# A change to a kernel

A Trainium2 kernel in raw Bass. Each change is traced through the code before it is run; then its result is given, and at the end why.

## The inputs

From the reference program:

~~~python
D_MODEL = 1024
BATCH = 1
SEQ = 1024
DEPTH = 1
GRID_W = 64
CTX_LEN = 256
EPS = 1e-6
HG_HEADS = 4
HG_DIM = 128
HG_WIDTH = HG_HEADS * HG_DIM
CHUNK = 32
ATT_HEADS = 8
ATT_KV_HEADS = 2
HEAD_DIM = 64
ATT_WIDTH = ATT_HEADS * HEAD_DIM
KV_WIDTH = ATT_KV_HEADS * HEAD_DIM
WINDOW = 128
BLOCK = 128
ROPE_THETA = 10000.0
D_FF = ((8 * D_MODEL + 3 * 256 - 1) // (3 * 256)) * 256
CTX_COLS = 3 * HG_WIDTH + 2 * KV_WIDTH
IN_COLS = CTX_COLS + 2 * HG_WIDTH + ATT_WIDTH + 2 * D_MODEL
_first_inputs = first_inputs
_narrow_inputs = first_inputs
N_GROUPS = 4
GROUP_W = D_MODEL // N_GROUPS
MIX_W = N_GROUPS * GROUP_W
SSD_HEAD_DIM = 64
SSD_HEADS = GROUP_W // SSD_HEAD_DIM
SSD_BC_GROUPS = 2
SSD_STATE = 128
SSD_CONV = 3
SSD_CHUNK = 128
SSD_XBC = GROUP_W + 2 * SSD_BC_GROUPS * SSD_STATE
SSD_IN = GROUP_W + SSD_XBC + 2 * SSD_HEADS
NA_HEAD_DIM = 64
NA_HEADS = GROUP_W // NA_HEAD_DIM
NA_KH = 8
NA_KW = 16
NA_QB = 16
NA_KSPAN = 32
NA_IN = 3 * GROUP_W
ML_HEAD_DIM = 64
def setup_inputs(seed=0):
    out = dict(first_inputs(seed))
    for name, value in second_inputs(seed + 1).items():
        if name != "x":
            out[name + "_2"] = value
    return out
def setup_inputs(seed=0):
    import zlib
    import numpy as np
    out = dict(_drawn_inputs(seed))
    spreads = {}
    factors = {'ctx': 3.575,
     'hgrn_lb_logits': 3.073,
     'q_norm_w': 8.0,
     'k_norm_w': 8.0,
     'attn_sinks': 5.25}
    for name, (base, spread) in spreads.items():
        noise = np.random.default_rng([zlib.crc32(name.encode()), seed]).standard_normal(out[name].shape)
        drawn = base * np.exp(spread * noise) if base else spread * noise
        out[name] = jnp.asarray(drawn.astype(out[name].dtype))
    for name, factor in factors.items():
        out[name] = (out[name] * factor).astype(out[name].dtype)
    return out
~~~

## The kernel

This version passes the check below. Parts that the changes do not touch are left out, as marked.

~~~python
import math
from contextlib import ExitStack
import numpy as np
import concourse.bass as bass
from concourse import mybir
F32 = mybir.dt.float32
F32R = mybir.dt.float32r
I32 = mybir.dt.int32
ALU = mybir.AluOpType
ACT = mybir.ActivationFunctionType
AX = mybir.AxisListType
P = 128
# ... lines 13 to 17 left out
HALF = 512
# ... lines 19 to 24 left out
for _name, _w in (
# ... lines 26 to 28 left out
    ("ib", 1), ("fb", 1), ("ml_g", 256), ("hcw", 18), ("hcb", 6), ("hb1", 1), ("hb2", 1), ("hfreq", 2),
# ... lines 30 to 102 left out
        self.big, self.at, self.end = big, at, end
# ... lines 104 to 132 left out
class Program:
# ... lines 134 to 148 left out
        self.ps = ctx.enter_context(nc.psum_tensor("banks", [P, 8, HALF], F32))
# ... lines 150 to 170 left out
        self.vch = self.sem("vector_step")
# ... lines 172 to 199 left out
        at = {n: M_F + 4096 + 2048 * i for i, n in enumerate((
            "b11_low", "b21_low", "b11_high", "b21_high", "b11", "b21", "b12", "t2", "b22", "t3", "b22_high", "b12_high", "b12_low", "b22_low"))}
        raw = {n: self.plain(f"block_{n}", at[n], 4 * HALF)(4, HALF) for n in ("b11", "b21", "b12", "b22", "t2", "t3")}
        raw["t1"], raw["t4"] = raw["b11"], raw["b21"]
        parts = {n: self.rounded(f"block_{n}", at[n], 4 * HALF)(4, HALF) for n in (
            "b11_low", "b21_low", "b11_high", "b21_high", "b22_high", "b12_high", "b12_low", "b22_low")}
# ... lines 206 to 228 left out
    def rounded(self, name, at, n=KT * T):
# ... lines 230 to 237 left out
    def col(self, name, i=0, n=1, parts=P):
        at = PP[name][0] + i
        return self.pp[0:parts, at:at + n]
    def param(self, name, parts=P):
        at, w = PP[name]
# ... lines 243 to 250 left out
        for engine in ("tensor", "scalar", "vector"):
# ... lines 252 to 280 left out
        for engine in ("sync", "tensor", "gpsimd", "vector", "scalar"):
# ... lines 282 to 320 left out
def linear_fm(pg, name, w, ktiles, act, n_tiles, spans, evac, engine, per_group=2, first=None):
# ... lines 322 to 376 left out
    pg.stage(name=name, sync=sync, tensor=tensor, **{engine: read})
# ... lines 378 to 403 left out
    pg.stage(name=name, sync=sync, tensor=tensor, **{engine: read})
# ... lines 405 to 438 left out
        self.pg, self.squares, self.rs = pg, squares, rs
# ... lines 440 to 447 left out
        self.pg.achain(e)(e.activation(v, bank, ACT.Ln, bias=self.pg.eps[:, 0:1], scale=1.0 / D))
        e.activation(v, v, ACT.Exp, scale=-0.5).then_inc(self.rt.sem, 1)
class SplitNorm:
    def __init__(self, pg, scale, shift, high, low, y, rs=None, kept=None):
        self.pg, self.scale, self.shift, self.high, self.low, self.y, self.kept = pg, scale, shift, high, low, y, kept
# ... lines 453 to 482 left out
def linear_split(pg, name, w, evac, act=None, first=None, early=None):
# ... lines 484 to 501 left out
    pg.squares = squares = Squares(pg, [(2 * (i // fills) + t, s) for i, (t, s) in enumerate(place)])
# ... lines 503 to 576 left out
            weights(1)
            early.take(e, 6, early.banks[0])
            early.take(e, 7, early.banks[1])
        if act is not None:
            tiles(4, KT)
        if early is None:
            weights(1)
        for g in range(NG):
            if g + 2 < NG:
                weights(g + 2)
            for q in range(fills):
                i = fills * g + q
                if i == NG * fills - 2:
                    squares.roots.root(e, 0, sum_bank)
                if i == NG * fills - 1:
                    squares.ahead.first_rounded(e, 0, 6)
                e.wait_ge(pg.ps_free, f0 + i + 1)
                squares.square(e, i)
                if i in (NG * fills - 4, NG * fills - 3):
                    squares.ahead.first_weights_high(e, i - (NG * fills - 4))
        squares.ahead.first_rounded(e, 6, KT)
    def vector(e):
        def weights(g):
            if early is not None and not late(g):
                act_split.wait(e, KT)
            for n, c in enumerate(parts(g)):
                high.wait(e, g + 2 if g else n + 1)
                e.tensor_tensor(low_of(g)[:, g % 2, c], pg.slots[(g0 + g) % 2][:, c], SH[:, g % 2, c].bitcast(F32),
                                ALU.subtract).then_inc(split.sem, 1)
        def tiles(a, b):
            for i, k in enumerate(order[a:b], a):
                act_high.wait(e, i + 1)
                e.tensor_tensor(HL[:, k, :], act[:, k, :], HH[:, k, :].bitcast(F32), ALU.subtract).then_inc(act_split.sem, 1)
        if act is not None:
            tiles(0, 4)
        if early is not None:
            act_split.wait(e, 4)
        weights(0)
        if early is not None:
            weights(1)
        elif act is not None:
            tiles(4, KT)
        if early is None:
            weights(1)
        if first:
            first(e)
        if early is not None:
            early.add(e)
            tiles(4, KT)
        e.wait_ge(pg.ps_free, f0)
        for g in range(NG):
            for q in range(fills):
                t, s = place[fills * g + q]
                f = f0 + fills * g + q
                e.wait_ge(pg.ps_full, f + 1)
                evac(e, 2 * g + t, s, pg.ps[:, f % 8, :], (s * HALF, (s + 1) * HALF)).then_inc(pg.ps_free, 1)
                i = fills * g + q
                squares.add(e, i)
                if i in (NG * fills - 4, NG * fills - 3):
                    squares.ahead.first_weights_low(e, i - (NG * fills - 4))
                if i == NG * fills - 2:
                    squares.ahead.first_scaled(e, 0, 6)
            if g + 2 < NG:
                weights(g + 2)
        squares.ahead.first_scaled(e, 6, KT)
    squares.raw_free = lambda e: split.wait(e, NG + 1)
    pg.stage(name=name, sync=sync, tensor=tensor, scalar=scalar, vector=vector)
def filter_network(pg, xs):
    pg.rn_all = pg.perm_left(2 * 256)
    rn = pg.rn_all.rearrange("p (o x) -> p o x", o=2)
    pg.filter_sum, pg.filter_diff = (pg.scratch_dram(f"filter_{n}", P, NCH, 512) for n in ("sum", "diff"))
    win = Mem(pg.big, M_B1 + 6144, M_W1)(NCH, 256)
    m = Mem(pg.big, M_W1 + KT * TC, M_ROOTS)
    feats, e1, e2, e3 = (m(T) for _ in range(4))
    w1, w2, w3 = m(64), m(64), m(1024)
    HT, scr = m(2, 1024), m(2, 1024)
    SUM, DIFF = (v.rearrange("p (a b) -> p a b", a=2) for v in (e2, e3))
    tables, windows = pg.sem("filter_tables_loaded"), pg.sem("filter_window_loaded")
    a_rd, r_rd, s_rd, f_rd, f_cp = (pg.sem(f"hy_{n}") for n in ("layer", "angle", "sine", "filter", "filter_windowed"))
    sq_rd, ss_rd, rt_rd = (pg.shared_sem(f"norm_{n}", c) for n, c in (("squares", NCH), ("sums", NCH), ("roots", 1)))
# ... lines 657 to 663 stand in the diff
        e.dma_start(win, pg.d["hy_window"]).then_inc(windows, 16)
    def sync_store(e):
        for c in range(NCH):
            e.wait_ge(d_rd, c + 1)
            e.dma_start(pg.filter_sum[:, c, :], SUM[:, c % 2, :]).then_inc(stored[c % 2], 16)
            e.dma_start(pg.filter_diff[:, c, :], DIFF[:, c % 2, :]).then_inc(stored[c % 2], 16)
# ... lines 670 to 683 stand in the diff
            if c < NCH:
                if c >= 2:
                    e.wait_ge(f_cp, c - 1)
                for s in range(2):
                    mm = e.matmul(pg.ps[:, filter_bank(c) + s, :], e1[r64, c * P:(c + 1) * P], w3[r64, s * HALF:(s + 1) * HALF],
                                  start=True, stop=True)
                mm.then_inc(f_rd, 1)
            if c:
                sq_rd.wait(e, c)
                for o in range(2):
                    for d in range(2):
                        mm = e.matmul(pg.ps[:, 6 + o, 0:256], pg.ones, scr[:, (c - 1) % 2, 512 * o + 256 * d:512 * o + 256 * d + 256],
                                      start=(c == 1 and d == 0), stop=(c == NCH and d == 1))
                mm.then_inc(ss_rd.sem, 1)
            if c % 2:
# ... lines 699 to 706 stand in the diff
            if c >= 2:
                ss_rd.wait(e, c - 1)
            e.activation(scr[:, c % 2, :], HT[:, c % 2, :], ACT.Square).then_inc(sq_rd.sem, 1)
            yield 3
        xs.roots(e)
        ss_rd.wait(e, NCH)
        e.activation(rn, pg.ps[:, 6:8, 0:256], ACT.Sqrt, bias=pg.eps[:, 0:1]).then_inc(rt_rd.sem, 1)
# ... lines 714 to 728 stand in the diff
                e.wait_ge(f_rd, c + 1)
                if c >= 2:
                    e.wait_ge(d_rd, c - 1)
                for s in range(2):
                    ins = e.tensor_tensor(HT[:, c % 2, s * HALF:(s + 1) * HALF].rearrange("p (d x) -> p d x", d=2),
                                          pg.ps[:, filter_bank(c) + s, :].rearrange("p (d x) -> p d x", d=2),
                                          win[:, c:c + 1, :].to_broadcast([P, 2, 256]), ALU.mult)
                ins.then_inc(f_cp, 1)
            if c:
                n = c - 1
                sq_rd.wait(e, n + 1)
                if n >= 2:
                    e.wait_ge(stored[n % 2], 32 * (n // 2))
                v = HT[:, n % 2, :].rearrange("p (o d x) -> p o d x", o=2, d=2)
                if n == 0:
                    ch(e.memset(v[0:1, :, 1, :], 0.0))
                ch(e.tensor_tensor(wide(SUM[:, n % 2, :]), v[:, :, 0, :], v[:, :, 1, :], ALU.add))
                e.tensor_tensor(wide(DIFF[:, n % 2, :]), v[:, :, 0, :], v[:, :, 1, :], ALU.subtract).then_inc(d_rd, 1)
            if c % 2:
                yield 1
    def vector_after(e):
        rt_rd.wait(e, 1)
        pg.vchain(e)(e.reciprocal(rn, rn))
    pg.filter_after = vector_after
    def vector_stored(e):
        for n in range(2):
            e.wait_ge(stored[n], 16 * NCH)
    return {"stored": vector_stored, "sync_load": sync_load, "sync_store": sync_store, "tensor": tensor, "scalar": scalar, "vector": vector}
class InputSquares:
    def __init__(self, pg):
        self.pg = pg
        x, ctx = pg.x, pg.ctx_raw
        self.tiles = [(s, k, x[:, k, s * HALF:(s + 1) * HALF]) for s in range(2) for k in range(KT)] + [(2, k, ctx[:, k, :]) for k in range(KT)]
        m = Mem(pg.big, M_ROOTS, M_END - 4 * D)
        rs, buf = m(TA), m(HALF)
        self.rs = [rs[:, 0:HALF], rs[:, HALF:T], rs[:, T:TA]]
        self.sums = [pg.spare[:, 0, 0:HALF], pg.spare[:, 0, HALF:T], pg.spare[:, 1, 0:TC]]
        self.buf = [buf, pg.spare[:, 1, TC:TC + HALF]]
        self.squared, self.added = pg.sem("input_squares"), pg.shared_sem("norm_added", 3 * (KT - 1)).sem
        self.summed, self.logs = pg.sem("input_sums"), pg.shared_sem("norm_logs", 3).sem
    def adds_below(self, i):
        return i - -(-i // KT)
    def scalar(self, e):
        e.wait_ge(self.pg.x_loaded, 32)
        for i, (s, k, v) in enumerate(self.tiles):
            a = self.adds_below(i)
            if k and a >= 2:
                e.wait_ge(self.added, a - 1)
            dst = self.buf[a % 2][:, 0:v.shape[-1]] if k else self.sums[s]
            e.activation(dst, v, ACT.Square).then_inc(self.squared, 1)
            yield
    def pool(self, e):
        for i, (s, k, v) in enumerate(self.tiles):
            a = self.adds_below(i)
            if k:
                e.wait_ge(self.squared, i + 1)
                if a:
                    e.wait_ge(self.added, a)
                e.tensor_tensor(self.sums[s], self.sums[s], self.buf[a % 2][:, 0:v.shape[-1]], ALU.add).then_inc(self.added, 1)
    def tensor(self, e):
        e.wait_ge(self.added, 3 * (KT - 1))
        e.wait_ge(self.squared, 3 * KT)
        for s in range(2):
            e.matmul(self.pg.ps[:, 4 + s, :], self.pg.ones, self.sums[s], start=True, stop=True).then_inc(self.summed, 1)
        e.wait_ge(self.logs, 1)
        e.matmul(self.pg.ps[:, 4, 0:TC], self.pg.ones, self.sums[2], start=True, stop=True).then_inc(self.summed, 1)
    def roots(self, e):
        for s in range(3):
            e.wait_ge(self.summed, s + 1)
            w = self.rs[s].shape[-1]
            e.activation(self.rs[s], self.pg.ps[:, 4 + s % 2, 0:w], ACT.Ln, bias=self.pg.eps[:, 0:1], scale=1.0 / D).then_inc(self.logs, 1)
        e.wait_ge(self.logs, 3)
        for s in range(3):
            e.activation(self.rs[s], self.rs[s], ACT.Exp, scale=-0.5)
def modulation_first(pg):
    ng = MOD_FIRST // 2
    f0 = pg.fill
    pg.fill += ng
    m = Mem(pg.big, M_H, M_W1)
    slots, rows = m(ng, 2 * KT * P), m(2 * ng, D)
# ... lines 809 to 837 left out
    pg.input_squares = xs = InputSquares(pg)
# ... lines 839 to 863 left out
    pg.stage(name="modulation_1", sync=in_turn(filt["sync_load"], sync, filt["sync_store"]), tensor=weave(filt["tensor"], tensor),
             gpsimd=xs.pool, scalar=in_turn(lb_exps, weave(filt["scalar"], scalar)),
             vector=in_turn(lb_terms, weave(filt["vector"], vector), lb_bounds, filt["stored"]))
# ... lines 867 to 870 left out
        self.pg, self.gain = pg, gain
# ... lines 872 to 874 left out
        self.bank = pg.ps[:, 6, :]
# ... lines 876 to 882 left out
        pg, squares = self.pg, self.pg.squares
# ... lines 884 to 890 left out
        pg, squares = self.pg, self.pg.squares
# ... lines 892 to 898 left out
        pg = self.pg
# ... lines 900 to 903 left out
        pg.stage(name=name, sync=sync)
        return 16 * len(self.PIECES)
def setup(pg):
    pg.cond_ready = pg.sem("cond_ready")
    const = pg.sem("constants_set")
    pg.x_loaded = pg.sem("x_loaded")
    pg.ctx_raw = Mem(pg.big, M_W1, M_END)(KT, TC)
# ... lines 911 to 916 left out
        ch = pg.vchain(e)
# ... lines 918 to 926 left out
    pg.stage(name="setup", gpsimd=pool, vector=vector, scalar=scalar, tensor=tensor)
    modulation_first(pg)
def bounds(pg):
    pg.lb = pg.perm_left(8)
    pg.one_minus_lb = pg.perm_left(8)
# ... lines 932 to 940 left out
        ch = pg.vchain(e)
# ... lines 942 to 953 left out
        ch = pg.vchain(e)
# ... lines 955 to 962 left out
def modulation_rest(pg, part, at=None):
# ... lines 964 to 997 left out
def window_attention(pg):
# ... lines 999 to 1006 left out
    S = mx_(4, 641)
# ... lines 1008 to 1012 left out
    pg.hgrn_v, pg.v_kept = pg.scratch_dram("hgrn_values", 4, P, TA // P, P), pg.sem("hgrn_values_stored")
    yat = Mem(pg.big, M_YAT, M_YHG)(4, T)
    pg.yat = yat
# ... lines 1016 to 1057 left out
    pg.stage(name="attention_q", sync=q_sync, tensor=q_tensor)
# ... lines 1059 to 1141 left out
    def p_vector(e):
        ch = pg.vchain(e)
        modulations = mod_steps(e)
        ch(e.tensor_scalar(stat[:, 0, 0:1], pg.col("q_norm"), 0.125, None, ALU.mult))
# ... lines 1146 to 1151 left out
        def scale(t):
# ... lines 1153 to 1155 left out
            e.scalar_tensor_tensor(out=v, in0=v, scalar=stat[:, 0, 0:1] if t < 4 else pg.col("k_norm"),
# ... lines 1157 to 1169 left out
    pg.stage(name="attention_rotate", sync=v_sync, gpsimd=in_turn(pool, mod_pool), scalar=p_scalar,
             tensor=weave(p_tensor, v_tensor), vector=p_vector)
# ... lines 1172 to 1233 left out
    def vector(e):
        ch = pg.vchain(e)
        for p in range(N // 2):
            for i in (2 * p, 2 * p + 1):
# ... lines 1238 to 1246 left out
                e.tensor_scalar(nm[:, i:i + 1], mx[:, i:i + 1], pg.col("sink", h), -1.0, ALU.max,
# ... lines 1248 to 1252 left out
    pg.core_at = core_at = pg.at()
    def gpsimd(e):
# ... lines 1255 to 1257 left out
        for i in range(N):
# ... lines 1259 to 1262 left out
            e.tensor_copy(S[:, i % 4, 640:641], pg.col("sink", h)).then_inc(sinks, 1)
# ... lines 1264 to 1288 left out
    pg.stage(name="attention", tensor=tensor, vector=vector, gpsimd=gpsimd, scalar=scalar)
# ... lines 1290 to 1292 left out
        self.pg, self.f0 = pg, f0
# ... lines 1294 to 1324 left out
        at = self.slot(i)
# ... lines 1326 to 1331 left out
        self.pg, self.ring = pg, ring
# ... lines 1333 to 1338 left out
        pg, (i, s) = self.pg, divmod(p, 2)
# ... lines 1340 to 1343 left out
        bank = pg.ps[:, self.bank(p), :]
        e.matmul(bank, w_hi, pg.h1_high[k][:, a:b], start=(k == 0), stop=False)
        e.matmul(bank, w_hi, pg.h1_low[:, k, a:b], start=False, stop=False)
        mm = e.matmul(bank, w_lo, pg.h1_high[k][:, a:b], start=False, stop=(k == KT - 1))
# ... lines 1348 to 1359 left out
def hgrn(pg):
# ... lines 1361 to 1377 left out
    S = m(16, P)
# ... lines 1379 to 1389 left out
    pg.merge_ring = ring = MergeRing(pg, f0)
    pg.merge_gates = mg = MergeGates(pg, ring)
    (f_rd, l_rd, c_rd, n_rd, e_rd, q_rd, t_rd, k_cp, u_rd, s_rd, sc_rd, sm_rd, o_rd, o_cp,
# ... lines 1393 to 1399 left out
    pg.branches_dram = pg.scratch_dram("branch_inputs", KT, P, T)
    pg.branches_kept = pg.sem("branch_inputs_stored")
    pg.heads_kept = [pg.shared_sem("head_outputs_stored_0", 32), Signal(pg.loaded, 32)]
    pg.hgrn_done = done
# ... lines 1404 to 1447 left out
    def tensor(e):
# ... lines 1449 to 1503 left out
        def chunks(h):
            e.wait_ge(v_loaded[h % 2], 16 * (h // 2 + 1))
            e.wait_ge(q_rd, 2 * h + 2)
            for s in range(STEPS):
# ... lines 1508 to 1514 left out
                if 1 <= s <= 2 * NT:
# ... lines 1516 to 1520 left out
                    if E:
                        e.wait_ge(s_rd, E)
# ... lines 1523 to 1537 left out
                if s >= 2:
# ... lines 1539 to 1541 left out
                    if k >= 2:
                        L = 16 * h + u - 4
                        e.wait_ge(sm_rd, L + 1)
                        e.wait_ge(s_rd, 20 * h + u + 1)
# ... lines 1546 to 1664 left out
    def vector(e):
        ch = pg.vchain(e)
# ... lines 1667 to 1678 left out
        def gated(h):
            y_turned.wait(e, h + 1)
            for s in range(2):
                half = slice(s * HALF, (s + 1) * HALF)
                g = G[:, h % 2, half]
                ins = e.scalar_tensor_tensor(out=g, in0=pg.ps[:, s, :], scalar=pg.col("hg_norm"), in1=g,
# ... lines 1685 to 1700 left out
        for h in range(HEADS):
# ... lines 1702 to 1727 left out
            for s in range(2 * NT + 1):
                if s < 2 * NT:
# ... lines 1730 to 1735 left out
                    if E:
                        e.wait_ge(s_rd, E)
                    for n in range(4):
# ... lines 1739 to 1746 left out
                        else:
                            ins.then_inc(s_rd, 1)
# ... lines 1749 to 1773 left out
    pg.stage(name="hgrn", gpsimd=pool, sync=sync, tensor=tensor, scalar=scalar, vector=vector)
# ... lines 1775 to 1790 left out
    pg.merge_ring_0_used = lambda e: ring.used(e, ring.ALL - 3)
    pg.merge_full = lambda e: ring.used(e, ring.ALL - 1)
# ... lines 1793 to 1907 left out
    pg.stage(name="merge", gpsimd=pool, tensor=tensor, scalar=scalar, vector=vector)
# ... lines 1909 to 1932 left out
        self.pg, self.w, self.scale, self.shift, self.hidden, self.x_kept = pg, w_gu, scale, shift, hidden, x_kept
# ... lines 1934 to 2042 left out
        at = 4 * (n - DIRECT)
# ... lines 2044 to 2052 left out
        pg = self.pg
# ... lines 2054 to 2073 left out
        pg = self.pg
# ... lines 2075 to 2083 left out
        pg = self.pg
# ... lines 2085 to 2118 left out
        bank = self.bank(n, i)
# ... lines 2120 to 2182 left out
        pg = self.pg
# ... lines 2184 to 2211 left out
        at = 4 * (n // 2)
# ... lines 2213 to 2222 left out
        pg = self.pg
# ... lines 2224 to 2236 left out
        pg = self.pg
# ... lines 2238 to 2248 left out
        pg = self.pg
# ... lines 2250 to 2260 left out
        pg = self.pg
# ... lines 2262 to 2314 left out
        pg = self.pg
# ... lines 2316 to 2380 left out
def ffn(pg, name, w_gu, w_down, gate, scale, shift, mod=None, spill=None):
# ... lines 2382 to 2385 left out
    pg.squares = squares = Squares(pg, [(i % KT, i // KT) for i in range(2 * KT)])
# ... lines 2387 to 2533 left out
    pg.stage(name=name, sync=sync, gpsimd=pool, tensor=tensor, scalar=scalar, vector=vector)
# ... lines 2535 to 2541 left out
    pg.squares = squares = Squares(pg, [(t, 0) for t in range(KT)] + [(t, 1) for t in (*top_tiles, *low_tiles)])
# ... lines 2543 to 2801 left out
    pg.stage(name=name, sync=sync, gpsimd=pool, tensor=tensor, scalar=scalar, vector=vector)
    pg.together(name, 2)
def block_1(pg):
    pg.x_kept, pg.kept = pg.scratch_dram("x_kept", P, KT, T), [pg.sem(f"x_kept_{s}") for s in range(2)]
# ... lines 2806 to 2813 left out
NCH = T // C2
TWO_SPANS = [(0, HALF), (HALF, T)]
HY_F = 33
TURN_HI = 6.28125
TURN_LO = 2.0 * math.pi - TURN_HI
ROUND = 1.5 * 2.0 ** 23
# ... lines 2820 to 2853 left out
        ch(e.scalar_tensor_tensor(out=v, in0=v, scalar=0.0, in1=a3, op0=ALU.max, op1=ALU.add))
# ... lines 2855 to 2868 left out
def convolve(pg, e, ch, u, out, w, b, tile):
    n = 6
    ch(e.tensor_scalar(out, u[:, 1:T + 1], pg.col(w, n + tile), pg.col(b, tile), ALU.mult, ALU.add))
    ch(e.scalar_tensor_tensor(out=out, in0=u[:, 0:T], scalar=pg.col(w, tile), in1=out, op0=ALU.mult, op1=ALU.add))
    return e.scalar_tensor_tensor(out=out, in0=u[:, 2:T + 2], scalar=pg.col(w, 2 * n + tile), in1=out,
# ... lines 2874 to 2911 left out
class Projections:
# ... lines 2913 to 3061 left out
    def scalar(self, e, a, b):
# ... lines 3063 to 3065 left out
        for p in range(a, b):
# ... lines 3067 to 3077 left out
            if name == "rows":
                e.activation(m.DTr[:, half], bank[0:64], ACT.Identity, bias=pg.col("dt_bias", parts=64))
# ... lines 3080 to 3092 left out
            if p == 3:
                self.sp.scalar_exp(e)
                e.activation(m.small[0:64, 0:1], pg.col("a_log", parts=64), ACT.Exp).then_inc(self.decay, 1)
# ... lines 3096 to 3188 left out
def ssd(pg, m):
# ... lines 3190 to 3246 left out
    w_rd, u_rd, s_rd = (pg.shared_sem(f"chunk_{n}", len(order)) for n in ("weighted", "updates", "states"))
    def tensor(e):
        for n, (s, d, c) in enumerate(order):
            w_rd.wait(e, n + 1)
            if n >= 2:
                s_rd.wait(e, n - 1)
# ... lines 3253 to 3257 left out
    def vector(e):
# ... lines 3259 to 3261 left out
        for n in range(len(order) + 2):
# ... lines 3263 to 3267 left out
            if n >= 2:
# ... lines 3269 to 3274 left out
                e.tensor_tensor(ST[:, d, nx, :], ST[:, d, nx, :], pg.ps[:, n % 2, 0:256], ALU.add).then_inc(s_rd.sem, 1)
                s_rd.wait(e, n - 1)
# ... lines 3277 to 3373 left out
def neighbourhood(pg, proj):
# ... lines 3375 to 3508 left out
    def vector(e):
# ... lines 3510 to 3512 left out
        for t in range(2):
            ch(e.scalar_tensor_tensor(out=y[:, 2 + t, :], in0=y[:, 2 + t, :], scalar=pg.col("na_g", t), in1=rr,
                                      op0=ALU.mult, op1=ALU.mult))
    return [attention, {"name": "na_norm", "tensor": tensor, "vector": vector, "scalar": scalar}], pool
def mlstm(pg, proj):
# ... lines 3518 to 3576 left out
    def vector(e):
# ... lines 3578 to 3581 left out
        ch(e.tensor_scalar(NB, NB, pg.col("fb", parts=64), -1.0, ALU.add, ALU.mult))
        ch(e.tensor_scalar(LI, LI, pg.col("ib", parts=64), None, ALU.add))
# ... lines 3584 to 3674 left out
    w_rd, u_rd, s_rd = (pg.shared_sem(f"chunk_{n}", len(order)) for n in ("weighted", "updates", "states"))
    def tensor(e):
        for n, (s, d, c) in enumerate(order):
            w_rd.wait(e, n + 1)
            if n >= 2:
                s_rd.wait(e, n - 1)
# ... lines 3681 to 3685 left out
    def vector(e):
# ... lines 3687 to 3689 left out
        for n in range(len(order) + 2):
# ... lines 3691 to 3695 left out
            if n >= 2:
# ... lines 3697 to 3704 left out
                ins.then_inc(s_rd.sem, 1)
                s_rd.wait(e, n - 1)
# ... lines 3707 to 3823 left out
class Hyena:
# ... lines 3825 to 3924 left out
    def conv_vector(self, e):
# ... lines 3926 to 3930 left out
        for t in range(6):
            out = self.XC[:, t, :]
            e.wait_ge(self.middle_tap, t + 1)
            ch(e.scalar_tensor_tensor(out=out, in0=U[:, t, 0:T], scalar=pg.col("hcw", t), in1=out, op0=ALU.mult, op1=ALU.add))
            e.scalar_tensor_tensor(out=out, in0=U[:, t, 2:T + 2], scalar=pg.col("hcw", 12 + t), in1=out, op0=ALU.mult,
# ... lines 3936 to 3954 left out
    def conv_scalar(self, e):
        pg = self.pg
        e.wait_ge(self.u_loaded, 16)
        for t in range(6):
            e.activation(self.XC[:, t, :], self.U[:, t, 1:T + 1], ACT.Identity, bias=pg.col("hcb", t),
                         scale=pg.col("hcw", 6 + t)).then_inc(self.middle_tap, 1)
# ... lines 3961 to 4155 left out
def block_2(pg):
# ... lines 4157 to 4251 left out
    pg.last_norm = LastNorm(pg, lambda k: pg.col("final_g", k))
    pg.stored = pg.sem("output_stored")
    pg.stored_all = pg.last_norm.stage("norm_final", pg.stored)
def block_2_layout(l0, o, gu):
# ... lines 4256 to 4287 left out
    bands = (HY_F - 1) // 2
    tt = np.linspace(0.0, 1.0, T, dtype=f)
    ff = np.linspace(1e-4, bands - 1, bands, dtype=f)
    ang = (f(2.0 * math.pi) * (np.arange(T, dtype=f) / f(T))[:, None] * ff[None]).astype(f)
# ... lines 4292 to 4294 left out
    deltas = np.abs(np.linspace(math.log(1e-2) / 1.5, math.log(1e-2) / 0.3, 256, dtype=f))
    o["hy_window"] = np.exp(-tt[:, None] * deltas[None]).astype(f)[order].reshape(NCH, P, 256).transpose(1, 0, 2)
    turns = (order[:, None] * n[None, 0:T // 2]) % (2 * T) * (np.pi / T)
# ... lines 4298 to 4383 left out
def lay_out(i):
# ... lines 4385 to 4443 left out
    put("hb1", column(np.concatenate([l0["hy_b1_2"], pad])))
    put("hb2", column(np.concatenate([l0["hy_b2_2"], pad])))
    put("hfreq", column(np.stack([np.concatenate([l0["hy_freq_2"][n], pad]) for n in range(2)])))
# ... lines 4447 to 4462 left out
~~~

## The check

Each version is built for the chip and then run in the instruction-level simulator with its race detector on. The run must end, and the outputs must be finite and agree with the reference within bounds. A version can fail by a data race, a semaphore race, a deadlock, NaN or inf, wrong values, a read of memory that it has not written, or a refusal by the build. The simulator fills memory that was never written with NaN and refuses most reads of bytes that still belong to an earlier tile.

## Change 1, to the kernel above

~~~diff
--- before.py
+++ after.py
@@ -657,7 +657,7 @@
     d_rd, stored = pg.sem("hy_sum_and_difference"), [pg.sem(f"hy_filter_stored_{n}") for n in range(2)]
     r64 = slice(0, 64)
     wide = lambda v: v.rearrange("p (o x) -> p o x", o=2)
-    filter_bank = lambda c: 2 + 2 * ((c + 1) % 2)
+    filter_bank = lambda c: 2 + 2 * (c % 2)
     def sync_load(e):
         for dst, src in ((feats[0:HY_F], "hy_feats"), (w1[0:HY_F], "hy_w1"), (w2[0:64], "hy_w2"), (w3[0:64], "hy_w3")):
             e.dma_start(dst, pg.d[src]).then_inc(tables, 16)
@@ -670,14 +670,14 @@
     def tensor(e):
         e.wait_ge(tables, 64)
         for layer in range(2):
-            if layer:
-                e.wait_ge(s_rd, 1)
             for s in range(2):
-                mm = e.matmul(pg.ps[0:64, 4 + s, :], w1[0:HY_F] if layer == 0 else w2[r64],
-                              (feats[0:HY_F] if layer == 0 else e1[r64])[:, s * HALF:(s + 1) * HALF], start=True, stop=True)
-            mm.then_inc(a_rd, 1)
-        e.wait_ge(s_rd, 2)
+                if layer:
+                    e.wait_ge(s_rd, s + 1)
+                e.matmul(pg.ps[0:64, 4 + s, :], w1[0:HY_F] if layer == 0 else w2[r64],
+                         (feats[0:HY_F] if layer == 0 else e1[r64])[:, s * HALF:(s + 1) * HALF], start=True, stop=True).then_inc(a_rd, 1)
         for c in range(NCH + 1):
+            if c < 2:
+                e.wait_ge(s_rd, 3 + c)
             if c == NCH:
                 e.wait_ge(f_cp, NCH)
                 xs.tensor(e)
@@ -699,8 +699,10 @@
                 yield 1
     def scalar(e):
         for layer in range(2):
-            e.wait_ge(r_rd, layer + 1)
-            e.activation(e1[r64], e2[r64], ACT.Sin).then_inc(s_rd, 1)
+            for s in range(2):
+                at = slice(s * HALF, (s + 1) * HALF)
+                e.wait_ge(r_rd, 2 * layer + s + 1)
+                e.activation(e1[r64][:, at], e2[r64][:, at], ACT.Sin).then_inc(s_rd, 1)
         yield 1
         for c in range(NCH):
             e.wait_ge(f_cp, c + 1)
@@ -714,15 +716,17 @@
     def vector(e):
         ch = pg.vchain(e)
         for layer in range(2):
-            e.wait_ge(a_rd, layer + 1)
-            x, k = e2[r64], e3[r64]
-            ch(e.tensor_scalar(x, pg.ps[r64, 4:6, :].rearrange("p a b -> p (a b)"), pg.col("hb1" if layer == 0 else "hb2", parts=64),
-                               pg.col("hfreq", layer, parts=64), ALU.add, ALU.mult))
-            ch(e.tensor_scalar(k, x, 1.0 / (2.0 * math.pi), ROUND, ALU.mult, ALU.add))
-            ch(e.tensor_scalar(k, k, -ROUND, None, ALU.add))
-            ch(e.scalar_tensor_tensor(out=x, in0=k, scalar=-TURN_HI, in1=x, op0=ALU.mult, op1=ALU.add))
-            ch(e.scalar_tensor_tensor(out=x, in0=k, scalar=-TURN_LO, in1=x, op0=ALU.mult, op1=ALU.add))
-            e.tensor_scalar(x, x, 3.1415925, -3.1415925, ALU.min, ALU.max).then_inc(r_rd, 1)
+            for s in range(2):
+                at = slice(s * HALF, (s + 1) * HALF)
+                e.wait_ge(a_rd, 2 * layer + s + 1)
+                x, k = e2[r64][:, at], e3[r64][:, at]
+                ch(e.tensor_scalar(x, pg.ps[r64, 4 + s, :], pg.col("hb1" if layer == 0 else "hb2", parts=64),
+                                   pg.col("hfreq", layer, parts=64), ALU.add, ALU.mult))
+                ch(e.tensor_scalar(k, x, 1.0 / (2.0 * math.pi), ROUND, ALU.mult, ALU.add))
+                ch(e.tensor_scalar(k, k, -ROUND, None, ALU.add))
+                ch(e.scalar_tensor_tensor(out=x, in0=k, scalar=-TURN_HI, in1=x, op0=ALU.mult, op1=ALU.add))
+                ch(e.scalar_tensor_tensor(out=x, in0=k, scalar=-TURN_LO, in1=x, op0=ALU.mult, op1=ALU.add))
+                e.tensor_scalar(x, x, 3.1415925, -3.1415925, ALU.min, ALU.max).then_inc(r_rd, 1)
         e.wait_ge(windows, 16)
         for c in range(NCH + 1):
             if c < NCH:
~~~

### Trace

1. Hunks in order.
   - `filter_bank`: even `c` now takes PSUM banks 2,3 and odd `c` takes banks 4,5. These were the other way round.
   - `tensor`: `a_rd` is incremented per 512-column half. Layer 1 waits `s_rd` per half. The wait `s_rd` 2 becomes `s_rd` 3 at `c` 0 and 4 at `c` 1. Touches `w1`, `w2`, `feats`, `e1`, banks 4 and 5.
   - `scalar`: each `Sin` is split into two halves of `e2` and `e1`. Waits on `r_rd`, increments `s_rd`.
   - `vector`: the angle reduction is split into halves of `e2` and `e3`, reading one bank each. Waits on `a_rd`, increments `r_rd`.

2. Counts by hand. The tensor queue gives `a_rd` 1, 2 for layer 0 and 3, 4 for layer 1. Vector waits `2 * layer + s + 1`, which is 1, 2, 3, 4. Vector gives `r_rd` 1 to 4 and scalar waits 1 to 4. Scalar gives `s_rd` 1 to 4 and tensor waits 1, 2 (layer 1), then 3, 4. Each semaphore has one incrementing engine among the printed lines. Its increments come in that engine's queue order: the Trainium skill states that matmuls complete in program order and that Scalar and Vector queues are strict FIFO. A threshold therefore names one instruction.

3. Can the waits form a cycle? Matmul (0,0) and (0,1) wait only for `tables` 64, from four loads of 16. Vector then produces `r_rd` 1, scalar `s_rd` 1, tensor (1,0), `a_rd` 3. The second half runs likewise: `r_rd` 2, `s_rd` 2, (1,1), `a_rd` 4. Vector issues (0,1) before waiting `a_rd` 3, and `a_rd` 2 needs nothing from it. Scalar issues all four `Sin` before its first `yield 1`, so no woven instruction sits between them. Every wait points to an earlier step of the chain; no cycle.

4. Does matmul (1,0) overwrite bank 4 while vector still reads it? It waits `s_rd` 1. That follows `r_rd` 1, which is the last of the first half's vector operations. The PSUM read is the first of these and is passed through `ch`. The body of `vchain` is left out, but FIFO order already puts that read before the increment. Bank 5 is guarded alike by `s_rd` 2. While (1,0) writes bank 4, vector may read bank 5 for layer 0. Those are different banks, which the Trainium skill's PSUM page says run clean, so there is no collision.

5. Can scalar overwrite `e1` before layer 1 reads it? Layer 1 half 0 waits `r_rd` 3, which follows `a_rd` 3, the completion of (1,0) that read `e1[r64][:, 0:512]`. Half 1 uses `r_rd` 4 and `a_rd` 4 for columns 512 to 1023. Each matmul reads only its own half. Since each layer is a contraction over 64 partitions with columns independent, half-wise work gives the same numbers.

6. Can vector overwrite `e2` while `Sin` reads it? Layer 1 half 0 first writes `x` after `a_rd` 3. That matmul waited `s_rd` 1, the completion of the `Sin` reading `e2` half 0. Half 1 goes through `a_rd` 4 and `s_rd` 2. `e3` halves belong to vector alone here, and the producers that the next operation reads are passed through `ch` as before. The last `tensor_scalar` of a half carries only `r_rd`. The next instruction is the other half's first, which reads a PSUM bank and writes different columns, so it does not depend on it. After (1,1), vector goes to `HT`, also different bytes.

7. `e1` for the filter matmuls. At `c` 0 columns 0 to 127 are read with `s_rd` 3 reached, that is, layer 1 half 0. Scalar may still be writing columns 512 to 1023, which are disjoint. At `c` 1 the wait is 4. At `c` 2 and 3 the columns reach 511; `c` 4 starts at 512, and `s_rd` 4 was already met at `c` 1. With T 1024 and columns `c * P`, the last is `c` 7 at 896 to 1023, so `NCH` is 8. No column is read in its layer-1 form too early.

8. Banks for the filter loop. Question: at `c` 0, is vector still on layer 1 half 1? Yes, possibly, but it reads bank 5 while tensor writes 2 and 3. Under the old map `c` 0 would have written bank 5 during that read, so the swap of the parity is needed. At `c` 1, banks 4 and 5 are written after `s_rd` 4, so both layer-1 reads are over. `c` 2 writes 2,3 after `f_cp` 1, the copy of `c` 0. `c` 3 writes 4,5 after `f_cp` 2. `c` 7 writes 4,5 after `f_cp` 6, which covers `c` 5. Reader and writer both call the same `filter_bank(c)`.

9. The tail. `c` 7 now ends in 4,5, the banks of `xs.tensor`. At `c == NCH` the code does `e.wait_ge(f_cp, NCH)` first, so vector's read of `c` 7 is complete before `InputSquares` writes there. Banks 6,7 carry the sums and do not move. The banks of the modulation fills and of the setup stage are left out. The filter's set is still 2 to 5, and its first touch of 2,3 moves only from `c` 1 to `c` 0, both ahead of the first yield in the printed lines.

10. `SUM` and `DIFF` lie over `e2` and `e3`. The first write is at vector `c` 1 for `n` 0, columns 0 to 511 on all partitions. Could a `Sin` still read `e2`? Vector first waits `f_rd` 2, whose matmul followed `s_rd` 4, so all four `Sin` are finished. At `c` 0 vector writes only `HT`. That closes it without relying on scalar's later waits.

11. Operands. `pg.ps[r64, 4 + s, :]` is 64 by 512 in one bank, matching `x` of 64 by 512. The two pointer scalars keep their dtype and 64 partitions. Partition starts are 0 throughout. Each matmul still writes 512 fp32, one bank, with `start=True, stop=True`. Slicing `e1[r64][:, at]` yields a plain column slice, and the name `at` is local in both functions. `mm` is no longer set in the layer loop, but each later `mm.then_inc` follows an assignment in its own block, for instance the filter loop before `f_rd`. No memory is added.

12. Forecast: no fault was found. The riskiest new access is the `c` 0 filter matmul running beside the second half's angle and sine. It is closed by `filter_bank(0)` being banks 2,3, by disjoint `e1` columns, and by `s_rd` 3. The `c` 1 write into banks 4,5 is closed by `e.wait_ge(s_rd, 3 + c)`. What remains open is only the unseen bank use of the woven modulation. A pass is expected.

Verdict before the run: it passes the check (chance of passing: 94 in 100).

### Result

The version passed the check. It also gave the right result on a Trainium2 chip.

## Why change 1 passed

A near version failed with a data race:

~~~text
PsumBankConflict: PSUM bank conflict (core 0): PE WRITE(banks) and the earlier DVE READ(banks) both use PSUM bank 5, partitions 0-31, and nothing orders them: the earlier instruction is DVE instruction #28 and engine PE is only synchronized with DVE instructions through #27.
[cut]
~~~

From that version to this one:

~~~diff
--- before.py
+++ after.py
@@ -658,5 +658,5 @@
     r64 = slice(0, 64)
     wide = lambda v: v.rearrange("p (o x) -> p o x", o=2)
-    filter_bank = lambda c: 2 + 2 * ((c + 1) % 2)
+    filter_bank = lambda c: 2 + 2 * (c % 2)
     def sync_load(e):
         for dst, src in ((feats[0:HY_F], "hy_feats"), (w1[0:HY_F], "hy_w1"), (w2[0:64], "hy_w2"), (w3[0:64], "hy_w3")):
@@ -677,6 +677,6 @@
                          (feats[0:HY_F] if layer == 0 else e1[r64])[:, s * HALF:(s + 1) * HALF], start=True, stop=True).then_inc(a_rd, 1)
         for c in range(NCH + 1):
-            if c in (0, NCH // 2):
-                e.wait_ge(s_rd, 3 + c // (NCH // 2))
+            if c < 2:
+                e.wait_ge(s_rd, 3 + c)
             if c == NCH:
                 e.wait_ge(f_cp, NCH)
~~~

The place most likely to break is the first filter matmuls overlapping the angle reduction of layer 1's second half. Tensor now starts `c` 0 on `s_rd` 3, which follows `r_rd` 3 and so orders only the first half. Vector may still be reading bank 5 through `pg.ps[r64, 4 + s, :]` with `s` 1. `filter_bank = lambda c: 2 + 2 * (c % 2)` sends `c` 0 to banks 2 and 3. The filter loop first writes banks 4 and 5 at `c` 1, after `e.wait_ge(s_rd, 3 + c)` reaches 4, whose `Sin` follows `r_rd` 4 and so both reads.

The near version put `c` 0 in banks 4 and 5, also after `s_rd` 3, and waited for 4 only at `c` `NCH // 2`. Its message says PE wrote bank 5 while synchronized with DVE only through #27. Likely #27 is the increment to `r_rd` 3 and #28 the second half's PSUM read.

Both hunks are needed by the code: the new map with the late wait would let `c` 1 write bank 5 on `s_rd` 3 alone (not run). The old kernel was covered by `e.wait_ge(s_rd, 2)` after whole layers.

The rule is in the message, and the Trainium skill's PSUM page agrees: two engines on one bank and quadrant must be ordered.

The trace in hindsight. Step 8 decided it: it said that under the old map `c` 0 "would have written bank 5 during that read", which is the bank and the engine pair of the near version's message, and it closed `c` 1 with `s_rd` 4. Step 5 is wrong in one detail: layer 0 contracts over `HY_F`, 33 partitions, and only layer 1 over 64. The columns are independent either way, so its conclusion stands. 

Step 4 mentioned the left-out `vchain`, and step 9 left the banks of the modulation fills open. The simulator pass settles both for the check, and the chip run gave the right result too.

To carry over. When a wait on a whole layer is split into waits on halves, check for each early-started matmul which PSUM banks the unfinished half still reads, and that the bank rotation and the later wait together keep it out of them.
